# A change to a kernel

A Trainium2 kernel in Tile. Each change is traced through the code before it is run; then its result is given, and at the end why.

## The inputs

From the reference program:

~~~python
D_MODEL = 1024
BATCH = 1
SEQ = 1024
DEPTH = 1
DEC_BATCH = 1
DEC_SEQ = 32
PAST_LEN = 1024
CHUNK = 64
D_ATT = D_MODEL // 2
D_SSM = D_MODEL // 2
D_MIX = D_ATT + D_SSM
N_HEADS = D_ATT // 64
HEAD_DIM = 64
SSM_GROUP = 16
N_SSM_GROUPS = D_SSM // SSM_GROUP
STATE_DIM = 64
Q_BLOCK = 128
EPS = 1e-6
D_IN = 4 * D_ATT + 2 * D_SSM
kernel_name = 'hymba_s5_stickbreaking_stream_step'
~~~

The reference program's inputs, by name, type and shape:

~~~text
x_prompt: float32 [1, 1024, 1024]
x_sample: float32 [1, 32, 1024]
cache_k: float32 [1, 1, 1024, 8, 64]
cache_v: float32 [1, 1, 1024, 8, 64]
state_ssm_re: float32 [1, 1, 32, 64]
state_ssm_im: float32 [1, 1, 32, 64]
ln_g: float32 [1, 1024]
w_in: float32 [1, 1024, 3072]
ssm_a_re: float32 [1, 32, 64]
ssm_a_im: float32 [1, 32, 64]
ssm_log_dt: float32 [1, 32]
ssm_b_re: float32 [1, 32, 64, 16]
ssm_b_im: float32 [1, 32, 64, 16]
ssm_c_re: float32 [1, 32, 16, 64]
ssm_c_im: float32 [1, 32, 16, 64]
ssm_d: float32 [1, 512]
w_glu: float32 [1, 512, 512]
b_glu: float32 [1, 512]
g_att: float32 [1, 512]
g_ssm: float32 [1, 512]
w_out: float32 [1, 1024, 1024]
final_g: float32 [1024]
~~~

## The kernel

This version passes the check below. Parts that the changes do not touch are left out, as marked.

~~~python
import math
from contextlib import ExitStack
import concourse.bass as bass
import concourse.tile as tile
from concourse import mybir
from concourse._compat import with_exitstack
F32 = mybir.dt.float32
F32R = mybir.dt.float32r
BF = mybir.dt.bfloat16
I32 = mybir.dt.int32
AF = mybir.ActivationFunctionType
OP = mybir.AluOpType
D = 1024
TP = 1024
TS = 32
T = TP + TS
H = 8
KT = D // 128
EPS = 1e-6
TC = [(0, 256), (256, 384), (640, 416)]
# ... lines 21 to 26 stand in the diff
CW = 1057
RATIO = (0.55, 1.1, 1.1, 1.1, 1.1, 1.1, 1.1, 0.7)
VIRT = 1500.0
@with_exitstack
def hymba_step(ctx, tc, xT, xn, w_in, ln_g, kcT, vc, w_glu, b_glu, w_out, g_att, g_ssm, final_g,
               prm, h0, bmat, cvec, cbd, dsk, consts_in,
               y_out, kT_out, vT_out, st_out):
    nc = tc.nc
    const = ctx.enter_context(tc.tile_pool(name="const", bufs=1))
    big = ctx.enter_context(tc.tile_pool(name="big", bufs=1))
    wst = ctx.enter_context(tc.tile_pool(name="wst", bufs=2))
    dram = ctx.enter_context(tc.tile_pool(name="dram", bufs=1, space=bass.MemoryType.DRAM))
    psum = ctx.enter_context(tc.tile_pool(name="psum", bufs=1, space=bass.MemoryType.PSUM))
    ctx.enter_context(tc.manual_schedule())
    def pt(tag, n):
        return psum.tile([128, 512], F32, name=tag, tag=tag, bufs=n)
    def p_pj():
        return pt("pj", 2)
# ... lines 45 to 48 left out
    def p_pv():
        return pt("pv", 1)
    def act(out, in_, f=AF.Copy, **kw):
        nc.scalar.activation(out, in_, f, **kw)
    def tt(out, a, b, op, eng=None):
        (eng or nc.vector).tensor_tensor(out, a, b, op)
    def ts(out, a, s1, s2, o1, o2=None, eng=None):
        if o2 is None:
            (eng or nc.vector).tensor_scalar(out, a, s1, None, o1)
        else:
            (eng or nc.vector).tensor_scalar(out, a, s1, s2, o1, o2)
    lng = const.tile([128, KT], F32, name="lng")
    nc.sync.dma_start(lng, ln_g)
    xh = big.tile([128, KT, T], F32R, name="xh")
    xl = big.tile([128, KT, T], F32R, name="xl")
    raw_t, hi_t, lo_t = {}, {}, {}
    NWC = 24
    def w_load(ci):
        r = wst.tile([128, KT // 2, 128], F32, name="w_raw", bufs=1)
        nc.scalar.dma_start(r, w_in[ci // 2][:, KT // 2 * (ci % 2):KT // 2 * (ci % 2 + 1)])
        raw_t[ci] = r
    def w_split(ci, eng=None):
        if ci % 2 == 0:
            hi_t[ci // 2] = wst.tile([128, KT, 128], F32R, name="w_hi")
            lo_t[ci // 2] = wst.tile([128, KT, 128], F32R, name="w_lo")
        c = slice(KT // 2 * (ci % 2), KT // 2 * (ci % 2 + 1))
        h, l = hi_t[ci // 2][:, c], lo_t[ci // 2][:, c]
        act(h, raw_t[ci])
        tt(l, raw_t.pop(ci), h, OP.subtract, eng or nc.gpsimd)
    U0, GS0, Q0 = 0, 4, 8
# ... lines 79 to 85 left out
    mhalf = const.tile([128, 1], F32, name="mhalf")
    nc.vector.memset(mhalf, -0.5)
    gatt = const.tile([128, 4], F32, name="gatt")
    gssm = const.tile([128, 4], F32, name="gssm")
    bglu = const.tile([128, 4], F32, name="bglu")
    rsA = const.tile([128, 9], F32, name="rsA")
    rsS = const.tile([128, 9], F32, name="rsS")
    Q = {}
    def open_pair0():
        p0 = ctx.enter_context(tc.tile_pool(name="p0", bufs=1))
# ... lines 96 to 107 left out
        Q["sqA"] = p0.tile([128, T], F32, name="sqA")
    qB, kB, kL, vS = {}, {}, {}, {}
    kvst = ctx.enter_context(tc.tile_pool(name="kvst", bufs=2))
# ... lines 111 to 122 stand in the diff
        a_ = const.tile([128, 9], F32, name="sums1")
        b_ = const.tile([128, 9], F32, name="sums2")
        nc.vector.memset(s_, 1.0)
        for b in range(9):
            n = min(128, T - 128 * b)
            nc.tensor.matmul(pp[:n, b:b + 1], sq[:, 128 * b:128 * b + n], ones,
                             start=True, stop=True)
        nc.vector.tensor_copy(s_[:, 0:8], pp[:, 0:8])
        nc.vector.tensor_copy(s_[0:TS, 8:9], pp[0:TS, 8:9])
        rsqrt(rs, s_, 1.0 / 512, a_, b_)
    s2 = ExitStack()
    ss = s2.enter_context(tc.tile_pool(name="ss", bufs=1))
    pin = ss.tile([128, 3, 16], F32, name="pin")
    nc.sync.dma_start(pin, prm)
    xTr = xT.rearrange("(k p) t -> p k t", p=128)
    rsx = const.tile([128, T], F32, name="rsx")
    xin = tc.tile_pool(name="xin", bufs=1, side="right")
    xp = xin.__enter__()
    xr = {}
    def x_load(i):
        t0, n = TC[i]
        xr[i] = xp.tile([128, KT, n], F32, name=f"xr{i}")
        for k in range(0, KT, 4):
            nc.sync.dma_start(xr[i][:, k:k + 4], xTr[:, k:k + 4, t0:t0 + n])
    def x_split(i, k):
        t0, n = TC[i]
        c = xh[:, k, t0:t0 + n]
        act(c, xr[i][:, k], scale=lng[:, k:k + 1])
        nc.vector.scalar_tensor_tensor(xl[:, k, t0:t0 + n], xr[i][:, k], lng[:, k:k + 1], c,
# ... lines 152 to 168 stand in the diff
            nc.tensor.matmul(ps[:m, b:b + 1], sq[:, 0, 128 * b:128 * b + m], ones, start=True, stop=True)
            if m < 128:
                nc.vector.tensor_copy(rst[:m, 1, b0 + b:b0 + b + 1], ps[:m, b:b + 1])
                nb_ = b
            else:
                nb_ = b + 1
# ... lines 175 to 187 stand in the diff
        t0, n = TC[0]
        if h == 0:
            xr[0] = xp.tile([128, KT, n], F32, name="xr0")
        nc.scalar.dma_start(xr[0][:, c], xTr[:, c, t0:t0 + n])
# ... lines 192 to 194 left out
    nc.sync.dma_start(ident, consts_in[:, 0:128])
    cst = xp.tile([128, 160], F32, name="cst")
    nc.sync.dma_start(cst, consts_in[:, 128:288])
    nc.sync.dma_start(gatt, g_att)
    nc.sync.dma_start(gssm, g_ssm)
    nc.sync.dma_start(bglu, b_glu)
    nc.vector.memset(rst[:, 1], 1.0)
    for h in range(2):
        raw_t[h] = w0[:, 4 * h:4 * h + 4]
    for h in range(2):
        w_split(h, nc.vector)
        for k in range(4 * h, 4 * h + 4):
# ... lines 207 to 214 stand in the diff
            f[0] -= 1
        while later and later[0][0] <= 0:
            later.pop(0)[1]()
    def proj(ci, evac, bank=p_pj):
        wh, wl = hi_t.pop(ci), lo_t.pop(ci)
        for i, (t0, n) in enumerate(TC):
            ps = bank()
            for k in range(KT):
                for a, b, f in ((wh, xh, 0), (wh, xl, 1), (wl, xh, 2)):
                    nc.tensor.matmul(ps[:, :n], a[:, k], b[:, k, t0:t0 + n],
                                     start=(k == 0 and f == 0), stop=(k == KT - 1 and f == 2))
                if i < 2 and k == 4 and ci + 1 < NWC:
                    w_split(2 * ci + 2 + i)
                if k == 1 and i and 2 * ci + 2 + i < 2 * NWC:
                    w_load(2 * ci + 2 + i)
                yield 3 * (n + 6) / 2.4
                run_later()
            evac(i, t0, n, ps)
        yield 0.0
# ... lines 234 to 237 left out
    def flush():
        while later:
            run_later()
    def split_q(p, st):
        def evac(i, t0, n, ps):
            m = min(n, TP - t0)
            c = slice(t0, t0 + m)
# ... lines 245 to 248 left out
            tt(qa[64:128, c], qo[0:64, :m], qa[0:64, c], OP.subtract)
            tt(qb[0:64, c], qo[64:128, :m], qb[64:128, c], OP.subtract)
            if m < n:
                for hh in range(2):
                    r = slice(64 * hh, 64 * hh + 64)
                    s = 32 * (2 * (p % 2) + hh)
                    act(Q["BDh"][r, p, s:s + 32], qo[r, m:n])
                    tt(Q["BDl"][r, p, s:s + 32], qo[r, m:n], Q["BDh"][r, p, s:s + 32], OP.subtract)
        return evac
    def split_k(p, st):
        def evac(i, t0, n, ps):
            m = min(n, TP - t0)
            c = slice(t0, t0 + m)
            ko = scaled(i, t0, n, ps, st)
            nc.sync.dma_start(kT_out[p * 128:(p + 1) * 128, t0:t0 + n], ko[:, :n])
            ka, kb, kl = Q["K"], kB[p % 2], kL[p % 2]
# ... lines 265 to 274 left out
    def split_v(p, st):
        def evac(i, t0, n, ps):
            vo = scaled(i, t0, n, ps, st)
            nc.sync.dma_start(vT_out[p * 128:(p + 1) * 128, t0:t0 + n], vo[:, :n])
            def fin():
# ... lines 280 to 290 left out
            later.append([5, fin])
        return evac
    def stack_v(dst, src):
        for hh in range(2):
            act(dst[:, :, 192 * hh:192 * hh + 64], src[:, :, 64 * hh:64 * hh + 64])
        for hh in range(2):
            tt(dst[:, :, 64 + 64 * hh:128 + 64 * hh], src[:, :, 64 * hh:64 * hh + 64],
               dst[:, :, 192 * hh:192 * hh + 64], OP.subtract)
    def drain(g):
        for _ in g:
            pass
    def wout_gen():
        for k in range(KT):
            for c in (slice(0, 512), slice(512, 1024)):
                r = wst.tile([128, 512], F32, name="w_raw", bufs=1)
                nc.scalar.dma_start(r, w_out[:, k, c])
                yield 900.0
                act(xh[:, k, c], r)
                tt(xl[:, k, c], r, xh[:, k, c], OP.subtract, nc.gpsimd)
                yield 900.0
    with ExitStack() as s1:
        Y1 = {}
        def open_y1():
            nc.vector.tensor_copy(identb, ident)
            nc.vector.tensor_copy(maskb, cst)
            xin.__exit__(None, None, None)
            y1 = s1.enter_context(tc.tile_pool(name="y1", bufs=1, side="right"))
            Y1["y"] = y1.tile([128, 4, T], F32, name="y_nat")
            Y1["sq"] = y1.tile([128, T], F32, name="sqS")
# ... lines 320 to 331 stand in the diff
            n_p[0] += 1
            return P[:, n_p[0] - 1]
        gp = nc.gpsimd
        def stt(out, a, sc, b_, o1, o2):
            nc.vector.scalar_tensor_tensor(out, a, sc, b_, o1, o2)
        def exp_(out, x, t1, t2):
            ts(t1, x, 1.4426950408889634, MAGIC, OP.mult, OP.add, gp)
            ts(t1, t1, MAGIC, -126.0, OP.subtract, OP.max, gp)
            ts(t1, t1, 127.0, None, OP.min, None, gp)
            ts(t2, t1, -0.693359375, None, OP.mult, None, gp)
            tt(t2, t2, x, OP.add, gp)
            ts(out, t1, 2.12194440e-4, None, OP.mult, None, gp)
            tt(t2, t2, out, OP.add, gp)
            ts(out, t2, 1.0 / 5040, 1.0 / 720, OP.mult, OP.add, gp)
            for i in range(5, -1, -1):
                tt(out, out, t2, OP.mult, gp)
                ts(out, out, 1.0 / math.factorial(i), None, OP.add, None, gp)
            ts(t1, t1, 127.0, 8388608.0, OP.add, OP.mult, gp)
            ki = ss.tile([128, 16], I32, name="ki")
            gp.tensor_copy(ki, t1)
            tt(out, out, ki.bitcast(F32), OP.mult, gp)
        hpi = ss.tile([128, 1], F32, name="hpi")
        nc.vector.memset(hpi, math.pi / 2)
        def sincos(s_out, c_out, u, t1):
# ... lines 356 to 368 stand in the diff
        m8, ph, pl, p8 = pv(), pv(), pv(), pv()
        PWn = ss.tile([128, 16, 9], F32, name="PWn")
        are, aim, ldt = pin[:, 0], pin[:, 1], pin[:, 2]
        dt, mag, ang, fr, fi, w1, w2, w3, phi, den, x1, x2, sn, cs_, ar1 = [pv() for _ in range(15)]
        def params_a():
            exp_(dt, ldt, w1, w2)
            tt(ang, aim, dt, OP.mult, gp)
            ts(w1, ang, 1.0 / (2 * math.pi), MAGIC, OP.mult, OP.add, gp)
            ts(w1, w1, MAGIC, None, OP.subtract, None, gp)
            c1 = 6.28125
            c2 = 0.0019350051879882812
            c3 = 2 * math.pi - c1 - c2
            for c in (c1, c2, c3):
                ts(w2, w1, -c, None, OP.mult, None, gp)
                tt(ang, ang, w2, OP.add, gp)
            ts(phi, ang, 1.0 / (2 * math.pi), 0.5, OP.mult, OP.min, gp)
            ts(phi, phi, -0.5, None, OP.max, None, gp)
            tt(w3, are, dt, OP.mult, gp)
            exp_(mag, w3, w1, w2)
            tt(m8, mag, mag, OP.mult, gp)
            tt(m8, m8, m8, OP.mult, gp)
            tt(m8, m8, m8, OP.mult, gp)
            ts(p8, phi, 8.0, None, OP.mult, None, gp)
            ts(w1, p8, MAGIC, MAGIC, OP.add, OP.subtract, gp)
            tt(p8, p8, w1, OP.subtract, gp)
            ts(ph, p8, MAGIC / 4096, MAGIC / 4096, OP.add, OP.subtract, gp)
# ... lines 395 to 400 stand in the diff
            tt(den, x1, x2, OP.add)
            nc.vector.reciprocal(den, den)
            sincos(sn, cs_, phi, x1)
# ... lines 404 to 410 stand in the diff
                cm(PW[:, 0, :, s + 1:2 * s + 1], PW[:, 1, :, s + 1:2 * s + 1],
# ... lines 412 to 417 stand in the diff
            tt(x2, ai1, aim, OP.mult)
            tt(sn, ai1, are, OP.mult)
            tt(cs_, ar1, aim, OP.mult)
            tt(x1, x1, x2, OP.add)
# ... lines 422 to 477 stand in the diff
                for a in range(4):
# ... lines 479 to 484 stand in the diff
                nc.tensor.matmul(o, W[:, 0, a].rearrange("p j c -> p (j c)"), cb[:, 0, a],
                                 start=True, stop=False)
                nc.tensor.matmul(o, W[:, 1, a].rearrange("p j c -> p (j c)"), cb[:, 1, a],
# ... lines 488 to 493 stand in the diff
               dst[rr, 8 * m:8 * m + 8][:, None, :].to_broadcast([32, 16, 8]), OP.mult)
# ... lines 495 to 506 stand in the diff
            def evac(i, t0, n, ps):
                mm = min(n, TP - t0)
                for a, e, c in ((0, mm, t0 // 8), (mm, n, 129)):
                    if e > a:
                        tt(uj[:, :, c:c + (e - a) // 8], ps[:, a:e].rearrange("p (n j) -> p j n", j=8),
                           rsx[:, t0 + a:t0 + e].rearrange("p (n j) -> p j n", j=8), OP.mult)
                if i == 2:
# ... lines 514 to 528 stand in the diff
                for r in range(2):
                    for g2 in range(2):
                        nc.tensor.matmul(pb[g2 * 64:g2 * 64 + 64, r * NCH:(r + 1) * NCH],
# ... lines 532 to 571 stand in the diff
                for a in (a0, a0 + 1):
                    for g2 in range(2):
                        g = 2 * a + g2
                        o = py[g2][:, (a - a0) * NCH:(a - a0 + 1) * NCH]
                        r = slice(64 * g2, 64 * g2 + 64)
                        nc.tensor.matmul(o, Tg[:, :, g], U[:, g], start=True, stop=False)
                        for ri in range(2):
                            nc.tensor.matmul(o, V[r, ri, a].rearrange("p i c -> p (i c)"),
                                             S[r, ri, a, 0:NCH], start=False, stop=(ri == 1))
# ... lines 581 to 592 stand in the diff
                tg = Y1["g"][:, m, t0:t0 + n]
                act(tg, zo[:, :n], AF.Sigmoid)
                tt(tg, tg, zo[:, :n], OP.mult)
            return evac
        ev = {}
        def at_step(slot, k, f, *a):
# ... lines 599 to 632 stand in the diff
            gl = s1.enter_context(tc.tile_pool(name="gl", bufs=1, side="right"))
            G["p"] = gl
            G["h"] = gl.tile([128, 4, 512], F32R, name="wgh")
            G["l"] = gl.tile([128, 4, 512], F32R, name="wgl")
            for k in range(4):
                wgr = gl.tile([128, 512], F32, name="wgr")
# ... lines 639 to 644 stand in the diff
        YH = {}
        def glu_y(i):
            t0, n = TC[i]
            gl = G["p"]
            yh = gl.tile([128, 4, NM], F32R, name="yh")
            yl = gl.tile([128, 4, NM], F32R, name="yl")
            act(yh[:, :, :n], Y1["y"][:, :, t0:t0 + n])
# ... lines 652 to 657 stand in the diff
                ps = p_z()
                for k in range(4):
                    for f, (a, b) in enumerate(((G["h"], yh), (G["h"], yl), (G["l"], yh))):
                        nc.tensor.matmul(ps[:, :n], a[:, k, m * 128:(m + 1) * 128], b[:, k, :n],
                                         start=(k == 0 and f == 0), stop=(k == 3 and f == 2))
                sg = G["p"].tile([128, NM], F32, name="sg", bufs=2)
                act(sg[:, :n], ps[:, :n], AF.Sigmoid, bias=bglu[:, m:m + 1])
                yv = Y1["y"][:, m, t0:t0 + n]
                tt(yv, yv, sg[:, :n], OP.mult)
                sq = Y1["sq"][:, t0:t0 + n]
                if m == 0:
                    act(sq, yv, AF.Square)
# ... lines 670 to 697 stand in the diff
    qB[1] = at.tile([128, TP], F32R, name="qB1")
    kB[1] = at.tile([128, TP], F32R, name="kB1")
    kL[1] = at.tile([128, TP], F32R, name="kL1")
    vS[1] = at.tile([128, 8, 256], F32R, name="vS1")
    NC_ = 2
    cbuf = [at.tile([128, CW], F32, name=f"cb{i}") for i in range(NC_)]
# ... lines 704 to 707 left out
    flags = set()
# ... lines 709 to 713 left out
    def z_tile(mms, width, dst, mask):
# ... lines 715 to 717 left out
        if mask is not None:
            nc.tensor.matmul(ps[:, width - mask.shape[1]:width], identb, mask, start=False, stop=True)
        act(dst[0], ps[:, :width], AF.Sigmoid, scale=-SC)
        act(dst[1], ps[:, :width], AF.Sigmoid, scale=SC)
    def beta(n):
        if n <= 512:
            return at.tile([128, 512], F32, name="betaS", bufs=2)
        return at.tile([128, CW - 1], F32, name="betaL", bufs=4)
# ... lines 726 to 728 left out
    def s1_unit(p, h, j, out):
        q = Q["A"] if h == 0 else qB[p % 2]
        k = Q["K"] if h == 0 else kB[p % 2]
        r = slice(64 * h, 64 * h + 64)
        nm = 256 * (j + 1)
        fin = None
        for t in (2 * j, 2 * j + 1):
            n = 128 * (t + 1)
            c, be = c_tile(), beta(n if t % 2 else n + 128)
            out.append(be)
            o = CW - 1 - n
            qs = slice(128 * t, 128 * t + 128)
            for s0 in range(0, nm, 512):
# ... lines 742 to 746 left out
                if fin is not None:
                    s1_fin(*fin)
                    fin = None
                yield 2 * (e - s0 + 6) / 2.4 + 55
            fin = c, be, n
# ... lines 752 to 758 left out
        return (at.tile([128, 512], F32R, name="wth", bufs=3), at.tile([128, 512], F32R, name="wtl", bufs=3))
# ... lines 760 to 813 left out
        c, be = c_tile(), beta(CW - 1)
# ... lines 815 to 894 left out
    def pipeline():
# ... lines 896 to 901 left out
        live = []
# ... lines 903 to 907 left out
        for i, u in enumerate(units + [None, None]):
            out = []
            if u is None:
                first = iter(())
                n1 = 0
            elif u[0] == "dec":
                first = decode_s1(u[1], out)
                n1 = 10
            else:
# ... lines 917 to 922 left out
                n1 = 2 * (1 + j // 2)
# ... lines 924 to 986 left out
    def weave(main, fill):
# ... lines 988 to 1003 left out
        for c in main:
# ... lines 1005 to 1010 left out
            while have > 0 and not wait[1]:
# ... lines 1012 to 1015 left out
        while not wait[1]:
            assert step() is not None or wait[1]
# ... lines 1018 to 1039 left out
    with ExitStack() as s4:
        ou = s4.enter_context(tc.tile_pool(name="ou", bufs=2))
# ... lines 1042 to 1045 left out
        O, X, S = {}, {}, {}
# ... lines 1047 to 1055 left out
        def split(b):
            n, _ = blk(b)
            S[b] = ou.tile([128, 8, 128], F32R, name="oh"), ou.tile([128, 8, 128], F32R, name="ol")
# ... lines 1059 to 1065 left out
        for b in range(9):
# ... lines 1067 to 1072 left out
            for hf in range(2):
                cs = slice(512 * hf, 512 * hf + 512)
                for br, rs in ((1, rsS), (0, rsA)):
                    ps = p_z() if br else p_pj()
                    for k in range(4):
                        kk = 4 * br + k
# ... lines 1079 to 1081 left out
                    nc.vector.scalar_tensor_tensor(y[:n, cs], ps[:n], rs[:n, b:b + 1],
                                                   (xx if br else y)[:n, cs], OP.mult, OP.add)
# ... lines 1084 to 1086 left out
            sq = ou.tile([128, D], F32, name="sqy")
            nc.scalar.activation(sq[:n], y[:n], AF.Square, accum_out=s2_[:n, 0:1])
# ... lines 1089 to 1091 left out
def _layout(i):
    import numpy as np
    f = np.float32
    A = {k: np.asarray(v) for k, v in i.items()}
    x = np.concatenate([A["x_prompt"][0], A["x_sample"][0]], 0)
    perm = np.concatenate([m * 128 + np.arange(128).reshape(8, 16).T.reshape(-1) for m in range(4)])
# ... lines 1098 to 1104 left out
    w_in = np.stack([a.reshape(8, 128, 128).transpose(1, 0, 2) for a in order])
    w_glu = A["w_glu"][0][perm][:, perm].reshape(4, 128, 512).transpose(1, 0, 2)
    wo = A["w_out"][0]
    w_out = np.concatenate([wo[:512], wo[512:][perm]], 0).reshape(8, 128, 1024).transpose(1, 0, 2)
    col = lambda a: a.reshape(-1, 128).T
    pair = lambda a: a.reshape(16, 2, 64).transpose(1, 2, 0).reshape(128, 16)
    prm = np.stack([pair(A["ssm_a_re"][0]), pair(A["ssm_a_im"][0]),
                    pair(np.repeat(A["ssm_log_dt"][0][:, None], 64, 1))], 1)
    h0 = np.stack([pair(A["state_ssm_re"][0, 0]), pair(A["state_ssm_im"][0, 0])], 1)
    pairc = lambda a: a.reshape(16, 2, 64, 16).transpose(1, 2, 0, 3).reshape(128, 16, 16)
    bmat = np.stack([pairc(A["ssm_b_re"][0]), pairc(A["ssm_b_im"][0])], 1)
    ct = [A[n][0].transpose(0, 2, 1) for n in ("ssm_c_re", "ssm_c_im")]
    cvec = np.stack([pairc(a) for a in ct], 1)
    cbd = np.zeros((128, 2, 16, 2, 16), f)
    for g2 in range(2):
# ... lines 1120 to 1131 stand in the diff
        "w_glu": w_glu, "b_glu": col(A["b_glu"][0][perm]), "w_out": w_out,
        "g_att": col(A["g_att"][0]), "g_ssm": col(A["g_ssm"][0][perm]), "final_g": A["final_g"],
        "prm": prm, "h0": h0, "bmat": bmat, "cvec": cvec, "cbd": cbd.reshape(128, 2, 16, 32),
        "dsk": dsk, "consts_in": cst,
    }
_OUTS = [("y_out", (T, D)), ("kT_out", (512, T)), ("vT_out", (512, T)), ("st_out", (128, 4, 16))]
def kernel(**inputs):
    import numpy as np
    import concourse.bacc as bacc
    from concourse.bass_utils import run_bass_kernel_spmd
    nc = bacc.Bacc("TRN2", target_bir_lowering=False, num_devices=1)
    arrays, args = {}, []
    for name, a in _layout(inputs).items():
        a = np.ascontiguousarray(a)
        arrays[f"in_{name}"] = a
        args.append(nc.dram_tensor(f"in_{name}", a.shape, mybir.dt.from_np(a.dtype), kind="ExternalInput").ap())
    for name, shape in _OUTS:
        args.append(nc.dram_tensor(name, shape, F32, kind="ExternalOutput").ap())
# ... lines 1150 to 1152 left out
    y, kT, vT, st = (np.asarray(r[n]) for n, _ in _OUTS)
    heads = lambda a, n: a.T.reshape(1, 1, n, 8, 64)
# ... lines 1155 to 1158 left out
    return tuple(np.ascontiguousarray(a) for a in out)
~~~

## The check

Each version is built for the chip and then run in the instruction-level simulator with its race detector on. The run must end, and the outputs must be finite and agree with the reference within bounds. A version can fail by a data race, a semaphore race, a deadlock, NaN or inf, wrong values, a read of memory that it has not written, or a refusal by the build. The simulator fills memory that was never written with NaN and refuses most reads of bytes that still belong to an earlier tile. Tile gives a tile its slot at its first write; tiles of one tag take their slots in the order in which the code first writes them, while other ready work may be reordered; a deadlock over slots is found when the kernel is built.

## Change 1, to the kernel above

~~~diff
--- before.py
+++ after.py
@@ -21,6 +21,12 @@
 NM = 416
 NCH = 133
 NB = 134
+NK = 25
+RSW = (2, 2, 2)
+RSS = (9, 12, 16)
+PST = 18
+TMB = 1
+WAIT = {"W": 2, "U": 8, "b": 2, "S": 2, "glu": 4}
 MAGIC = 12582912.0
 TURN = 6.2831845
 NEG = -1e30
@@ -111,12 +117,13 @@
     ssm_d = [dram.tile([128, T], F32, name=f"ssm_d{m}") for m in range(4)]
     att_d = [dram.tile([128, T], F32, name=f"att_d{m}") for m in range(4)]
     def rsqrt(out, src, inv_n, t1, t2):
-        stt = nc.vector.scalar_tensor_tensor
-        ts(t1, src, inv_n, EPS, OP.mult, OP.add)
-        tt(out, t1, mhalf[:t1.shape[0]].to_broadcast(list(t1.shape)), OP.pow, nc.gpsimd)
-        stt(t2, t1, -0.5, out, OP.mult, OP.mult)
-        tt(t2, t2, out, OP.mult)
-        stt(out, t2, 1.5, out, OP.add, OP.mult)
+        g = nc.gpsimd
+        ts(t1, src, inv_n, EPS, OP.mult, OP.add, g)
+        tt(out, t1, mhalf[:t1.shape[0]].to_broadcast(list(t1.shape)), OP.pow, g)
+        tt(t2, out, out, OP.mult, g)
+        tt(t2, t2, t1, OP.mult, g)
+        ts(t2, t2, -0.5, 1.5, OP.mult, OP.add, g)
+        tt(out, out, t2, OP.mult, g)
     def sums(rs, sq):
         pp = p_tr()
         s_ = const.tile([128, 9], F32, name="sums")
@@ -152,17 +159,19 @@
                                        OP.mult, OP.subtract)
     def x_sq(i):
         act(xr[i], xr[i], AF.Square)
-    def x_add(i):
-        sq = xr[i]
-        for h in (4, 2, 1):
-            tt(sq[:, 0:h], sq[:, 0:h], sq[:, h:2 * h], OP.add)
     rsc = const.tile([128, 9], F32, name="rsc")
     rst = const.tile([128, 2, 9], F32, name="rst")
     def x_rs(i):
         t0, n = TC[i]
         sq = xr[i]
+        x_sq(i)
+        yield 1
+        for h in (4, 2, 1):
+            tt(sq[:, 0:h], sq[:, 0:h], sq[:, h:2 * h], OP.add)
+            yield 1
         nb = (n + 127) // 128
         b0 = t0 // 128
+        yield RSW[i]
         ps = p_tr()
         for b in range(nb):
             m = min(128, n - 128 * b)
@@ -175,13 +184,15 @@
         nc.vector.tensor_copy(rst[:, 1, b0:b0 + nb_], ps[:, :nb_])
         c = slice(b0, b0 + nb)
         rsqrt(rsc[:, c], rst[:, 1, c], 1.0 / D, rst[:, 0, c], rst[:, 1, c])
+        yield 6
         pb = p_tr()
         for b in range(nb):
             m = min(128, n - 128 * b)
             nc.tensor.matmul(pb[:, 128 * b:128 * b + m], rsc[:m, b0 + b:b0 + b + 1].to_broadcast([m, 128]),
                              ident[:m, :m], start=True, stop=True)
         act(rsx[:, t0:t0 + n], pb[:, :n])
-    w0 = xp.tile([128, KT, 128], F32, name="w0")
+        done.add(f"rs{i}")
+    w0 = ss.tile([128, KT, 128], F32, name="w0", tag="U", bufs=2)
     for h in range(2):
         c = slice(4 * h, 4 * h + 4)
         nc.sync.dma_start(w0[:, c], w_in[0][:, c])
@@ -207,8 +218,29 @@
             x_split(0, k)
     for k in range(KT):
         x_split(1, k)
-    x_sq(0)
-    x_add(0)
+    tasks, done = [], set()
+    now = [0]
+    def spawn(g):
+        tasks.append([0, g])
+    def tick():
+        now[0] += 1
+        for t in list(tasks):
+            w = t[0]
+            if (w not in done) if isinstance(w, str) else (w > now[0]):
+                continue
+            try:
+                w = next(t[1])
+            except StopIteration:
+                tasks.remove(t)
+                continue
+            t[0] = w if isinstance(w, str) else now[0] + w
+    def p_c():
+        n_b[0] += 1
+        return p_pv() if n_b[0] % 3 == 2 else p_pj()
+    def after(f, m):
+        if m >= 0:
+            yield f"{f}{m}"
+    n_b = [0]
     later = []
     def run_later():
         for f in list(later):
@@ -320,12 +352,12 @@
             Y1["g"] = y1.tile([128, 4, T], F32, name="tgs")
         h0t = ss.tile([128, 2, 16], F32, name="h0t")
         nc.sync.dma_start(h0t, h0)
-        bm = ss.tile([128, 2, 16, 16], F32, name="bm", tag="E")
+        bm = ss.tile([128, 2, 16, 16], F32, name="bm", tag="Y")
         nc.sync.dma_start(bm, bmat)
         dst = ss.tile([128, 32], F32, name="dst")
         nc.sync.dma_start(dst, dsk)
-        kidx = ss.tile([128, NB], F32, name="kidx")
-        nc.sync.dma_start(kidx, consts_in[:, 288:288 + NB])
+        kidx = ss.tile([128, NK], F32, name="kidx")
+        nc.sync.dma_start(kidx, consts_in[:, 288:288 + NK])
         P = ss.tile([128, 24, 16], F32, name="P")
         n_p = [0]
         def pv():
@@ -356,13 +388,17 @@
             act(s_out, u, AF.Sin, scale=TURN)
             stt(t1, u, -1.0, u, OP.mult, OP.min)
             act(c_out, t1, AF.Sin, scale=TURN, bias=hpi)
-        def cm(ore, oim, ar, ai, br, bi, t, eng=None):
-            tt(ore, ar, br, OP.mult, eng)
-            tt(t, ai, bi, OP.mult, eng)
-            tt(ore, ore, t, OP.subtract, eng)
-            tt(oim, ar, bi, OP.mult, eng)
-            tt(t, ai, br, OP.mult, eng)
-            tt(oim, oim, t, OP.add, eng)
+        def cms(ore, oim, ar, ai, br, bi, t, eng=None, conj=False):
+            for o, a, b, c, d, f in ((ore, ar, br, ai, bi, conj), (oim, ar, bi, ai, br, not conj)):
+                tt(o, a, b, OP.mult, eng)
+                yield
+                tt(t, c, d, OP.mult, eng)
+                yield
+                tt(o, o, t, OP.add if f else OP.subtract, eng)
+                yield
+        def cm(*a):
+            for _ in cms(*a):
+                pass
         PW = ss.tile([128, 2, 16, 9], F32, name="PW")
         bb = ss.tile([128, 2, 16, 16], F32, name="bb")
         fin = ss.tile([128, 4, 16], F32, name="fin")
@@ -395,6 +431,7 @@
             tt(pl, p8, ph, OP.subtract, gp)
             gp.memset(PW[:, 0, :, 0:1], 1.0)
             gp.memset(PW[:, 1, :, 0:1], 0.0)
+            done.add("pa")
         def params_b():
             tt(x1, are, are, OP.mult)
             tt(x2, aim, aim, OP.mult)
@@ -404,7 +441,7 @@
             tt(PW[:, 0, :, 1], mag, cs_, OP.mult)
             tt(PW[:, 1, :, 1], mag, sn, OP.mult)
         def params_c():
-            t9 = ss.tile([128, 16, 8], F32, name="t9")
+            t9 = ss.tile([128, 16, 8], F32, name="t9", tag="Ms")
             for s in (1, 2, 4):
                 br = PW[:, 0, :, s:s + 1].to_broadcast([128, 16, s])
                 bi = PW[:, 1, :, s:s + 1].to_broadcast([128, 16, s])
@@ -412,6 +449,7 @@
                    PW[:, 0, :, 1:s + 1], PW[:, 1, :, 1:s + 1], br, bi, t9[:, :, :s], gp)
             ts(PWn, PW[:, 1], -1.0, None, OP.mult, None, gp)
         def params_d():
+            yield "pb"
             ai1 = PW[:, 1, :, 1]
             ts(ar1, PW[:, 0, :, 1], -1.0, None, OP.add)
             tt(x1, ar1, are, OP.mult)
@@ -422,56 +460,93 @@
             tt(x2, sn, cs_, OP.subtract)
             tt(fr, x1, den, OP.mult)
             tt(fi, x2, den, OP.mult)
-            tb = ss.tile([128, 16, 16], F32, name="tb", tag="rot_t")
+            tb = ss.tile([128, 16, 16], F32, name="tb", tag="tW")
             frb = fr[:, :, None].to_broadcast([128, 16, 16])
             fib = fi[:, :, None].to_broadcast([128, 16, 16])
-            cm(bb[:, 0], bb[:, 1], bm[:, 0], bm[:, 1], frb, fib, tb)
-        M = {}
-        def s_rot(m):
-            g = slice(4 * m, 4 * m + 4)
-            rot = ss.tile([128, 2, 4, NB], F32, name="rot", bufs=2)
-            u = ss.tile([128, 4, NB], F32, name="rot_v")
-            v = ss.tile([128, 4, NB], F32, name="rot_t")
-            sb = [128, 4, NB]
+            for _ in cms(bb[:, 0], bb[:, 1], bm[:, 0], bm[:, 1], frb, fib, tb):
+                yield 1
+            done.add("pd")
+        M = {m: {} for m in range(4)}
+        RT = ss.tile([128, 2, 16, NK], F32, name="RT")
+        def angles():
+            u = ss.tile([128, 16, NK], F32, name="ang_u", tag="bst")
+            v = ss.tile([128, 16, NK], F32, name="ang_v", tag="W")
+            sb = [128, 16, NK]
             kb = kidx[:, None, :].to_broadcast(sb)
-            tt(v, kb, p8[:, g][:, :, None].to_broadcast(sb), OP.mult)
+            yield "pa"
+            tt(v, kb, p8[:, :, None].to_broadcast(sb), OP.mult)
+            yield 1
             ts(v, v, MAGIC, MAGIC, OP.add, OP.subtract)
-            tt(u, kb, ph[:, g][:, :, None].to_broadcast(sb), OP.mult)
+            yield 1
+            tt(u, kb, ph[:, :, None].to_broadcast(sb), OP.mult)
+            yield 1
             tt(u, u, v, OP.subtract)
-            tt(v, kb, pl[:, g][:, :, None].to_broadcast(sb), OP.mult)
+            yield 1
+            tt(v, kb, pl[:, :, None].to_broadcast(sb), OP.mult)
+            yield 1
             tt(u, u, v, OP.add)
+            yield 1
             ts(u, u, 0.5, -0.5, OP.min, OP.max)
-            sincos(rot[:, 1], rot[:, 0], u, v)
-            M[m] = {"rot": rot}
+            yield 1
+            sincos(RT[:, 1], RT[:, 0], u, v)
+            params_b()
+            done.add("pb")
+            yield 2
+            params_c()
+            done.add("pc")
         def s_tables(m):
-            e = nc.gpsimd
+            z = M[m]
             g = slice(4 * m, 4 * m + 4)
             cb = ss.tile([128, 2, 4, 32], F32, name="cb")
             nc.sync.dma_start(cb, cbd[:, :, g])
-            ts(cb[:, 1], cb[:, 1], -1.0, None, OP.mult)
             cv = ss.tile([128, 2, 4, 16], F32, name="cv")
             nc.sync.dma_start(cv, cvec[:, :, g])
-            ts(cv[:, 1], cv[:, 1], -1.0, None, OP.mult)
-            W = ss.tile([128, 2, 4, 8, 16], F32, name="W")
-            V = ss.tile([128, 2, 4, 8, 16], F32, name="V", bufs=2)
-            t = ss.tile([128, 4, 8, 16], F32, name="tW", tag="rot_t")
+            yield "pb"
+            yield from after("S", m - 1)
+            rot = z["rot"] = ss.tile([128, 2, 4, NB], F32, name="rot", bufs=2)
             tv = ss.tile([128, 4, 8, 16], F32, name="tV")
             sh = [128, 4, 8, 16]
+            far = [RT[:, r, g, 16:24][:, :, :, None].to_broadcast(sh) for r in range(2)]
+            near = [RT[:, r, g, 0:16][:, :, None, :].to_broadcast(sh) for r in range(2)]
+            ro = [rot[:, r, :, 0:128].rearrange("p q (a b) -> p q a b", b=16) for r in range(2)]
+            cm(ro[0], ro[1], far[0], far[1], near[0], near[1], tv, gp)
+            gp.tensor_copy(rot[:, :, :, 128], RT[:, :, g, 24])
+            gp.tensor_copy(rot[:, :, :, 129:NB], RT[:, :, g, 0:5])
+            dec = z["dec"] = ss.tile([128, 4, NB], F32, name="dec")
+            gp.tensor_copy(dec, m8[:, g][:, :, None].to_broadcast([128, 4, NB]))
+            gp.memset(dec[:, :, 0:1], 0.0)
+            gp.memset(dec[:, :, 129:130], 0.0)
+            done.add(f"rot{m}")
+            ts(cb[:, 1], cb[:, 1], -1.0, None, OP.mult, None, gp)
+            ts(cv[:, 1], cv[:, 1], -1.0, None, OP.mult, None, gp)
+            yield "pd"
+            yield from after("T", m - 1)
+            W = ss.tile([128, 2, 4, 8, 16], F32, name="W")
+            t = ss.tile([128, 4, 8, 16], F32, name="tW")
             pr = PW[:, 0, g, 0:8][:, :, ::-1][:, :, :, None].to_broadcast(sh)
             pi = PW[:, 1, g, 0:8][:, :, ::-1][:, :, :, None].to_broadcast(sh)
             xr_ = bb[:, 0, g][:, :, None, :].to_broadcast(sh)
             xi_ = bb[:, 1, g][:, :, None, :].to_broadcast(sh)
-            cm(W[:, 0], W[:, 1], pr, pi, xr_, xi_, t)
+            for _ in cms(W[:, 0], W[:, 1], pr, pi, xr_, xi_, t):
+                yield 1
+            z.update(cb=cb, W=W)
+            done.add(f"W{m}")
+            yield from after("Y", m - 2)
+            V = z["V"] = ss.tile([128, 2, 4, 8, 16], F32, name="V", bufs=2)
             pr = PW[:, 0, g, 1:9][:, :, ::-1][:, :, :, None].to_broadcast(sh)
             pi = PWn[:, g, 1:9][:, :, ::-1][:, :, :, None].to_broadcast(sh)
             xr_ = cv[:, 0][:, :, None, :].to_broadcast(sh)
             xi_ = cv[:, 1][:, :, None, :].to_broadcast(sh)
-            cm(V[:, 0], V[:, 1], pr, pi, xr_, xi_, tv, e)
-            M[m].update(cb=cb, W=W, V=V)
+            for _ in cms(V[:, 0], V[:, 1], pr, pi, xr_, xi_, tv, gp):
+                yield 1
+            done.add(f"V{m}")
         def s_mats(m):
             z = M[m]
-            W = z["W"]
-            cb = z["cb"]
+            yield f"W{m}"
+            yield WAIT["W"]
+            yield from after("S", m - 1)
+            yield from after("Y", m - TMB)
+            W, cb = z["W"], z["cb"]
             WT = ss.tile([128, 2, 4, 128], F32, name="WT")
             for r in range(2):
                 pp = p_tr()
@@ -479,6 +554,7 @@
                     nc.tensor.transpose(pp[:, a * 128:(a + 1) * 128],
                                         W[:, r, a].rearrange("p j c -> p (j c)"), ident)
                 act(WT[:, r], pp.rearrange("p (a b) -> p a b", a=4))
+                yield 1
             pm = p_tr()
             for a in range(4):
                 o = pm[:, a * 32:(a + 1) * 32]
@@ -488,6 +564,7 @@
                                  start=False, stop=True)
             Ms = ss.tile([128, 16, 8], F32, name="Ms")
             act(Ms, pm[:, :128].rearrange("p (g c) -> p c g", c=16))
+            yield 1
             dd = ss.tile([128, 16, 8], F32, name="dd")
             rr = slice(96, 128)
             tt(dd[rr], ident[rr, 112:128][:, :, None].to_broadcast([32, 16, 8]),
@@ -495,12 +572,13 @@
             tt(Ms[rr], Ms[rr], dd[rr], OP.add)
             md = dram.tile([128, 128], F32, name="md", bufs=2)
             nc.sync.dma_start(md, Ms.rearrange("p c g -> p (c g)"))
-            Tm = ss.tile([128, 8, 128], F32, name="Tm")
+            Tm = ss.tile([128, 8, 128], F32, name="Tm", bufs=TMB)
             nc.gpsimd.memset(Tm, 0.0)
             mdr = md.rearrange("(d c) n -> c d n", c=16)
             for j in range(8):
                 nc.sync.dma_start(Tm[16 * j:16 * j + 16, 0:8 - j], mdr[:, j:8])
             z.update(WT=WT, Tm=Tm)
+            done.add(f"T{m}")
         def u_evac(m):
             uj = ss.tile([128, 8, NCH], F32, name="uj", bufs=2)
             nc.gpsimd.memset(uj[:, :, 128:129], 0.0)
@@ -514,15 +592,24 @@
                     ud = dram.tile([8, 128, NCH], F32, name="ud", bufs=4)
                     nc.sync.dma_start(ud.rearrange("j p n -> p j n"), uj)
                     UD[m] = ud
+                    done.add(f"u{m}")
             return evac
         UD = {}
         def u_load(m):
+            yield f"u{m}"
+            yield from after("Y", m - 2)
+            yield 2
             U = ss.tile([128, 8, NCH], F32, name="U", bufs=2)
             nc.sync.dma_start(U, UD[m].rearrange("j (c g) n -> (j c) g n", g=8))
             M[m]["U"] = U
+            done.add(f"U{m}")
         def s_states(m):
             z = M[m]
-            U, WT, rot = z["U"], z["WT"], z["rot"]
+            yield f"T{m}"
+            yield f"U{m}"
+            yield from after("Y", m - 1)
+            yield WAIT["U"]
+            U, WT, rot, dec = z["U"], z["WT"], z["rot"], z["dec"]
             b = ss.tile([128, 2, 4, NB], F32, name="bst")
             for a in range(4):
                 pb = p_z()
@@ -532,40 +619,37 @@
                                          WT[:, r, a, g2 * 64:g2 * 64 + 64], U[:, 2 * a + g2],
                                          start=True, stop=True)
                 act(b[:, :, a, 1:NB], pb[:, :2 * NCH].rearrange("p (r n) -> p r n", r=2))
-            g = slice(4 * m, 4 * m + 4)
-            dec = ss.tile([128, 4, NB], F32, name="dec")
-            nc.vector.tensor_copy(dec, m8[:, g][:, :, None].to_broadcast([128, 4, NB]))
-            nc.vector.memset(dec[:, :, 0:1], 0.0)
-            nc.vector.memset(dec[:, :, 129:130], 0.0)
+                yield 1
             E = ss.tile([128, 2, 4, NB], F32, name="E")
-            t = ss.tile([128, 4, NB], F32, name="rot_t")
+            t = ss.tile([128, 4, NB], F32, name="st_t")
             n1 = slice(1, NB)
-            c, s = rot[:, 0, :, n1], rot[:, 1, :, n1]
-            br, bi = b[:, 0, :, n1], b[:, 1, :, n1]
-            tt(E[:, 0, :, n1], br, c, OP.mult)
-            tt(t[:, :, n1], bi, s, OP.mult)
-            tt(E[:, 0, :, n1], E[:, 0, :, n1], t[:, :, n1], OP.add)
-            tt(E[:, 1, :, n1], bi, c, OP.mult)
-            tt(t[:, :, n1], br, s, OP.mult)
-            tt(E[:, 1, :, n1], E[:, 1, :, n1], t[:, :, n1], OP.subtract)
-            nc.vector.memset(E[:, :, :, 0:1], 0.0)
-            for r in range(2):
-                nc.vector.tensor_copy(E[:, r, :, 129], h0t[:, r, 4 * m:4 * m + 4])
+            gp.memset(E[:, :, :, 0:1], 0.0)
+            yield WAIT["b"]
+            for _ in cms(E[:, 0, :, n1], E[:, 1, :, n1], rot[:, 0, :, n1], rot[:, 1, :, n1],
+                         b[:, 0, :, n1], b[:, 1, :, n1], t[:, :, n1], None, True):
+                yield 1
+            nc.vector.tensor_copy(E[:, :, :, 129], h0t[:, :, 4 * m:4 * m + 4])
             for r in range(2):
                 nc.vector.tensor_tensor_scan(E[:, r].rearrange("p a n -> p (a n)"),
                                              dec.rearrange("p a n -> p (a n)"),
                                              E[:, r].rearrange("p a n -> p (a n)"), 0.0,
                                              OP.mult, OP.add)
-            cm(b[:, 0], b[:, 1], E[:, 0], E[:, 1], rot[:, 0], rot[:, 1], t)
-            for r in range(2):
-                nc.vector.tensor_copy(fin[:, r, 4 * m:4 * m + 4], b[:, r, :, 128])
-                nc.vector.tensor_copy(fin[:, 2 + r, 4 * m:4 * m + 4], b[:, r, :, 133])
+                yield 1
+            for _ in cms(b[:, 0], b[:, 1], E[:, 0], E[:, 1], rot[:, 0], rot[:, 1], t):
+                yield 1
+            f4 = fin.rearrange("p (s r) g -> p s r g", r=2)
+            for i_, n in ((0, 128), (1, 133)):
+                gp.tensor_copy(f4[:, i_, :, 4 * m:4 * m + 4], b[:, :, :, n])
             z["S"] = b
+            done.add(f"S{m}")
         def s_out(m):
             z = M[m]
+            yield f"S{m}"
+            yield f"V{m}"
+            yield WAIT["S"]
             U, Tm, V, S = z["U"], z["Tm"], z["V"], z["S"]
             Tg = Tm.rearrange("p i (c g) -> p (i c) g", g=8)
-            Y = ss.tile([128, 8, NCH], F32, name="Y", tag="E")
+            Y = ss.tile([128, 8, NCH], F32, name="Y")
             Yv = Y.rearrange("p (a h) n -> p h a n", h=2)
             for a0 in (0, 2):
                 py = [p_z(), p_z()]
@@ -581,12 +665,14 @@
                 for g2 in range(2):
                     act(Yv[:, g2, a0:a0 + 2], py[g2][:, :2 * NCH].rearrange("p (g n) -> p g n", g=2),
                         AF.Gelu_apprx_tanh)
+                yield 1
             yd = dram.tile([128, 8, NCH], F32, name="yd", bufs=2)
             nc.sync.dma_start(yd, Y)
-            yj = ss.tile([128, 8, NCH], F32, name="uj", bufs=2)
+            yj = ss.tile([128, 8, NCH], F32, name="yj", tag="uj", bufs=2)
             nc.sync.dma_start(yj, yd.rearrange("(i c) g n -> (c g) i n", c=16))
             nc.gpsimd.tensor_copy(Y1["y"][:, m, 0:TP].rearrange("p (n i) -> p i n", i=8), yj[:, ::-1, 0:128])
             nc.gpsimd.tensor_copy(Y1["y"][:, m, TP:T].rearrange("p (n i) -> p i n", i=8), yj[:, ::-1, 129:133])
+            done.add(f"Y{m}")
         def gs_evac(m):
             def evac(i, t0, n, ps):
                 zo = scaled(i, t0, n, ps, kvst)
@@ -599,34 +685,28 @@
             ev.setdefault((slot, k), []).append((f, a))
         def slot(i, g):
             for k, _ in enumerate(g):
+                tick()
                 for f, a in ev.pop((i, k), []):
                     f(*a)
             assert not [e for e in ev if e[0] == i], ev
         for k in range(KT):
             at_step(0, k + 1, x_split, 2, k)
-        at_step(0, 8, x_sq, 1)
-        at_step(0, 8, x_add, 1)
-        at_step(0, 9, params_b)
-        at_step(0, 9, params_c)
-        at_step(0, 10, x_rs, 0)
-        at_step(0, 12, x_sq, 2)
-        at_step(0, 12, x_add, 2)
-        at_step(0, 20, x_rs, 1)
-        at_step(0, 21, params_d)
-        at_step(1, 2, x_rs, 2)
+        for i in range(3):
+            at_step(0, RSS[i], spawn, x_rs(i))
+        at_step(0, PST, spawn, angles())
+        at_step(0, PST, spawn, params_d())
         params_a()
         at_step(1, 8, open_y1)
-        at_step(1, 8, s_rot, 0)
-        at_step(1, 10, s_tables, 0)
+        at_step(0, 23, spawn, s_tables(0))
         for m in range(4):
-            at_step(m + 2, 0, u_load, m)
-            at_step(m + 2, 2, s_mats, m)
-            at_step(m + 2, 8, s_states, m)
+            at_step(m + 1, 0, spawn, u_load(m))
+            at_step(m + 1, 0, spawn, s_mats(m))
+            at_step(m + 1, 1, spawn, s_states(m))
             if m < 3:
-                at_step(m + 2, 12, s_rot, m + 1)
-                at_step(m + 2, 14, s_tables, m + 1)
-            at_step(m + 3, 6, s_out, m)
+                at_step(m + 2, 0, spawn, s_tables(m + 1))
+            at_step(m + 2, 0, spawn, s_out(m))
         def open_glu():
+            yield "Y3"
             nc.sync.dma_start(st_out, fin)
             s2.close()
             open_pair0()
@@ -639,6 +719,8 @@
                 nc.sync.dma_start(wgr, w_glu[:, k])
                 act(G["h"][:, k], wgr)
                 tt(G["l"][:, k], wgr, G["h"][:, k], OP.subtract)
+                yield 1
+            done.add("G")
         def lag(f):
             return lambda *a: later.append([6, lambda: f(*a)])
         G = {}
@@ -652,6 +734,9 @@
             tt(yl[:, :, :n], Y1["y"][:, :, t0:t0 + n], yh[:, :, :n], OP.subtract)
             YH[i] = yh, yl
         def glu(i):
+            yield "G" if i == 0 else f"glu{i - 1}"
+            glu_y(i)
+            yield WAIT["glu"]
             t0, n = TC[i]
             yh, yl = YH[i]
             for m in range(4):
@@ -670,28 +755,35 @@
                 else:
                     act(sg[:, :n], yv, AF.Square)
                     tt(sq, sq, sg[:, :n], OP.add, nc.gpsimd)
-        def ssm_gate(m):
-            yv = Y1["y"][:, m]
-            nc.vector.scalar_tensor_tensor(yv, yv, gssm[:, m:m + 1], Y1["g"][:, m], OP.mult, OP.mult)
-            nc.sync.dma_start(ssm_d[m], yv)
-        at_step(6, 18, open_glu)
-        at_step(7, 4, glu_y, 0)
-        at_step(7, 16, glu, 0)
-        at_step(7, 18, glu_y, 1)
-        at_step(8, 10, glu, 1)
-        at_step(8, 12, glu_y, 2)
-        at_step(9, 4, glu, 2)
-        at_step(9, 20, lambda: sums(rsS, Y1["sq"]))
-        for m in range(4):
-            at_step(10, 4 + 4 * m, ssm_gate, m)
+                yield 2
+            done.add(f"glu{i}")
+        def ssm_gate():
+            yield "glu2"
+            for m in range(4):
+                yv = Y1["y"][:, m]
+                nc.vector.scalar_tensor_tensor(yv, yv, gssm[:, m:m + 1], Y1["g"][:, m], OP.mult, OP.mult)
+                nc.sync.dma_start(ssm_d[m], yv)
+                yield 2
+            sums(rsS, Y1["sq"])
+        at_step(6, 0, spawn, open_glu())
+        for i in range(3):
+            at_step(6, 0, spawn, glu(i))
+        at_step(6, 0, spawn, ssm_gate())
+        def until(f):
+            while f not in done:
+                assert tasks
+                tick()
         slot(0, proj(U0, lag(u_evac(0)), p_z))
         for m in range(1, 4):
-            slot(m, proj(U0 + m, u_evac(m)))
+            slot(m, proj(U0 + m, u_evac(m), p_c))
         for m in range(4):
-            slot(4 + m, proj(GS0 + m, gs_evac(m)))
+            slot(4 + m, proj(GS0 + m, gs_evac(m), p_c))
+        until("G")
         slot(8, proj(Q0, split_q(0, kvst)))
         slot(9, proj(Q0 + 1, split_k(0, kvst)))
         slot(10, proj(Q0 + 2, split_v(0, kvst)))
+        while tasks:
+            tick()
         flush()
     s3 = ctx.enter_context(ExitStack())
     at = s3.enter_context(tc.tile_pool(name="at", bufs=1))
@@ -1120,12 +1212,12 @@
         cbd[64 * g2:64 * g2 + 64, :, :, g2] = cvec[64 * g2:64 * g2 + 64]
     dsk = np.zeros((128, 32), f)
     dsk[112:128] = A["ssm_d"][0].reshape(32, 16).T
-    cst = np.zeros((128, 288 + NB), f)
+    cst = np.zeros((128, 288 + NK), f)
     cst[:, 0:128] = np.eye(128)
     r = np.arange(128)
     cst[:, 128:256] = np.where(r[None, :] >= r[:, None], NEG, 0.0)
     cst[:, 256:288] = np.where(r[None, :32] >= (r % 32)[:, None], NEG, 0.0)
-    cst[:, 288:] = np.concatenate([np.arange(129), np.arange(5)])
+    cst[:, 288:] = np.concatenate([np.arange(16), 16 * np.arange(9)])
     return {
         "xT": x.T, "xn": x, "w_in": w_in, "ln_g": col(A["ln_g"][0]),
         "kcT": A["cache_k"][0, 0].reshape(1024, 512).T, "vc": A["cache_v"][0, 0].reshape(1024, 512),
~~~

### Trace

1. The diff, hunk by hunk.
- Constants: `NK = 25`, `RSW`, `RSS = (9, 12, 16)`, `PST`, `TMB`, `WAIT`.
- `rsqrt`: all on GpSimd, Newton step reordered.
- `x_rs`: becomes a generator with `x_sq(i)` and the adds inside; yields of 1, `RSW[i]` and 6; `done.add(f"rs{i}")`. `w0` moves to pool `ss`, tag `U`.
- `tasks`, `spawn`, `tick`, `p_c`, `after` are added; `run_later` stays.
- Tags: `bm` to `Y`, `kidx` to width 25, `t9` to `Ms`, `tb` to `tW`.
- `cms` with `conj`; `cm` drives it.
- `s_rot` goes; `angles` and `RT` build a coarse and a fine table, and `s_tables` multiplies them into `rot` and fills `dec`.
- `s_mats`, `u_load`, `s_states`, `s_out`, `open_glu`, `glu`, `ssm_gate` become generators with named waits.
- `slot` calls `tick()` at each step; steps are rescheduled; `p_c` supplies banks from slot 1 on.
- `_layout`: 25 index columns.

2. `rsqrt`. t1 = x/n + eps and out = t1^-0.5. Then t2 = out·out, times t1, then `-0.5, 1.5`, and out·t2 gives y(1.5 - 0.5xy²). In `x_rs`, `src` and `t2` are both `rst[:, 1, c]`; `src` is read by the first instruction, before t2 is written. All printed operands are in SBUF, so GpSimd may take them. In `sums`, `a_` and `b_` are distinct. The call in the last phase is left out, so nothing is concluded about its scratch operands.

3. `cms`. Without `conj`: ore = ar·br - ai·bi, oim = ar·bi + ai·br. With `conj`, a = rot = (c, s), b = (br, bi): ore = c·br + s·bi, oim = c·bi - s·br. The removed lines computed br·c + bi·s and bi·c - br·s, so the values agree.

4. Rotation tables. `kidx` holds 0..15 and then 0, 16, ..., 128, that is 16 + 9 = 25 columns, equal to `NK`. `far` takes columns 16..23 (0 to 112), `near` takes 0..15, and ro is [128, 4, 8, 16], so column 16a + b gets angle 16a + b. Column 128 takes RT column 24 (128). Columns 129..133 take RT 0..4, five columns. This equals the former `arange(129), arange(5)`, up to rounding.

5. Step numbers of a `proj` generator. Each chunk i yields once per k, eight times, so yields 0..7 belong to chunk 0, 8..15 to chunk 1, 16..23 to chunk 2, and yield 24 is the `yield 0.0`. `slot` does `tick()` and then the events of step k; the generator is then resumed and first calls `run_later()`.

6. When does `u_evac(0)` run for chunk 0 in slot 0? The call is `slot(0, proj(U0, lag(u_evac(0)), p_z))`. After step 7 the generator resumes, calls `run_later()`, and `evac` appends `[6, ...]`. The counter becomes 5 after step 8, 4 after 9, 3 after 10, 2 after 11, 1 after 12, 0 after 13. So the evacuation is issued after step 13 and before step 14. It reads `rsx[:, t0 + a:t0 + e]`, here columns 0..255.

7. Who writes `rsx[:, 0:256]`, and when? Only `act(rsx[:, t0:t0 + n], pb[:, :n])` at the end of `x_rs(0)`. Its spawn is at step 9, after that step's tick. `now` is k + 1 in slot 0.
- Step 10: `x_sq(0)`, yield 1.
- Steps 11, 12, 13: the adds for h = 4, 2, 1, each with yield 1.
- Step 14: `nb` and `b0`, then `yield RSW[i]` = 2.
- Step 16: `ps`, the copy into `rst`, `rsqrt`, then `yield 6`.
- Step 22: the broadcast matmuls and the write of `rsx[:, 0:256]`.
The read of step 6 is issued after step 13, nine steps ahead of the write.

8. Could the model of the steps be off by some amount? The removed schedule checks it. There `x_rs(0)` ran whole at step 10, before 13. Chunk 1 was appended after step 15, ran after 21, and `x_rs(1)` was at 20. Chunk 2 was appended after 23, there is no `run_later` after 24, and it ran after slot 1 step 5, with `x_rs(2)` at step 2. All three sat just ahead of their readers, so the count stands, and the gap in the new version is far larger than an off-by-one.

9. Does anything hold the reader back? `done.add(f"rs{i}")` is set, but no printed line yields `rs0` or tests it. `lag` appends a plain counter of 6, and `run_later` looks only at counters. `tick` holds only entries of `tasks`, and the evacuation is in `later`. Tile derives dependencies from the order of tracing, so a read traced before the first write gets no edge from that write. The write would be held behind the read instead.

10. The other chunks. `x_rs(1)`: spawn 12, square 13, adds 14 to 16, yield of 2 at 17, sums at 19, then 6 more, which is `now` = 26, slot 1 step 0. Its evacuation is issued after slot 0 step 21, so it also reads `rsx[:, 256:640]` unwritten. `x_rs(2)`: spawn 16, square 17, adds 18 to 20, 21, sums at 23 (`now` 24), write at `now` 30, slot 1 step 4. Its evacuation comes after step 5, so chunk 2 is in order. `open_y1` at slot 1 step 8 closes `xin` only after that.

11. Squaring in place against the splits: `x_split(2, k)` runs at steps 1..8, `x_sq(2)` at 17; `x_split(0, ...)` and `x_split(1, ...)` come before slot 0. Those are in order.

12. PSUM in the generators. `s_mats`, `s_states`, `s_out` and `x_rs` each evacuate a bank before their next yield, so no task holds a bank over a tick. `p_c` alternates `pj` and `pv`, each at most 416 columns, one bank. No fault is visible there.

13. Tags in `ss`. `ang_v` (tag `W`) is last read in `sincos`, before `pb`; `s_tables(0)` waits for `pb` and `pd` before it writes `W`. `bm` (tag `Y`) is last read before `pd`, and `s_out(0)` comes after `S0`. `w0` shares tag `U`; its two splits are issued before slot 0. These close.

14. Weighing. The reads of `rsx` in steps 6, 7 and 10 happen on every schedule, since the order of tracing is fixed by step counts. `rsx` is a `const` tile with no earlier write in the printed code, so those bytes were never written when chunk 0 is evacuated. NaN in the outputs would be only the later consequence, and the read itself should be met first. The forecast is a failure by a read of unwritten memory.

Verdict before the run: it reads memory that it has not written, or goes out of bounds (chance of passing: 5 in 100).

### Result

The version deadlocked.

~~~text
DeadlockException: Deadlock detected!
Tile cb_849 (needed by I-850, InstDMACopy from kernel.py::501) is waiting for a slot of tag 'cb' (without tag= or offset=, a tile's tag is its name) of pool 'ss' (bufs=1); all of that tag's slots are held by cb_668.
Tile w_raw_915 (needed by I-916, InstDMACopy from kernel.py::74) is waiting for a slot of tag 'w_raw' (without tag= or offset=, a tile's tag is its name) of pool 'wst' (bufs=1); all of that tag's slots are held by w_raw_771.
Tile tr_944 (needed by I-945, InstMatmult from kernel.py::561) is waiting for a slot of tag 'tr' (without tag= or offset=, a tile's tag is its name) of pool 'psum' (bufs=2); all of that tag's slots are held by tr_923, tr_933.
If the tiles on a line above must be live at the same time, raise bufs= for their tag or give some of them another tag.
  line 1242, in kernel: with tile.TileContext(nc) as tc:
~~~

## Trying a fix

`s_tables(2)` allocates `cb_849` at slot 3 step 1; `s_mats(1)` reads `cb_668` only at step 12, in I-945. On in-order queues, behind I-850 on sync stand the `yd`/`yj` DMAs; GpSimd waits there in `s_out(0)`, so the next `w_split` cannot free `w_raw_771`. I-916 (`w_raw_915`) then holds the ScalarE copies that free `tr_923` and `tr_933`, and I-945 gets no `tr_944`. The load placed before `after("S", m - 1)` sets this off; `cv` has the same slip. A repair must allocate both after their former readers; S(m-1) follows T(m-1) and V(m-1). More buffers would cost space. Separately, steps 6, 7 and 10 hold: `RSS` brings two `rsx` writes too late. Spawns at 0 and 8 write at 13 and 21.

~~~diff
--- before.py
+++ after.py
@@ -24,5 +24,5 @@
 NK = 25
 RSW = (2, 2, 2)
-RSS = (9, 12, 16)
+RSS = (0, 8, 16)
 PST = 18
 TMB = 1
@@ -498,10 +498,10 @@
             z = M[m]
             g = slice(4 * m, 4 * m + 4)
+            yield "pb"
+            yield from after("S", m - 1)
             cb = ss.tile([128, 2, 4, 32], F32, name="cb")
             nc.sync.dma_start(cb, cbd[:, :, g])
             cv = ss.tile([128, 2, 4, 16], F32, name="cv")
             nc.sync.dma_start(cv, cvec[:, :, g])
-            yield "pb"
-            yield from after("S", m - 1)
             rot = z["rot"] = ss.tile([128, 2, 4, NB], F32, name="rot", bufs=2)
             tv = ss.tile([128, 4, 8, 16], F32, name="tV")
~~~

Each `cb` and `cv` now follows every traced reader of its predecessor, so the ring over sync, GpSimd, ScalarE and TensorE opens. No buffer is added. `rsx` chunks 0 and 1 are written in ticks 13 and 21, just before the lagged reads; chunk 2 keeps its margin. The squares still follow their splits. The margin of the `rsx` order is zero steps, and the left-out `rsqrt` call or a later pool could hide another fault. Chance of passing: 72 in 100.

The patched version passed the check.

The run confirms that the build orders and the outputs agree, on the simulator, not on a chip. Neither hunk was tested alone. The patch cures the fault for the check. It gives up loading `cb` and `cv` ahead of `S(m - 1)` and the later start of the sums of chunks 0 and 1. "A repair must allocate both after their former readers" is too strong: `bufs=2` for both tags is another possible repair. It was not tried, and the printed lines do not show whether the space is there. V before S rests on tick counts, not on a wait.

## Why change 1 failed

The deciding rule, from the message and the code: a slot is freed by all its accessors, and an in-order queue must not wait on one stuck behind it. Before the change, `s_mats` stood at step 2 and `s_tables` for the next m at step 14 of the same slot. For `rsx`, the rule is that a read traced before the first write gets no edge from it.

On a chip. The build stops while the instructions are being ordered, so no program exists and nothing reaches a chip.

The trace in hindsight. Step 13 stopped short. What it says of its tags holds, but it checked only `W`, `Y` and `U` and never visited `cb`, whose DMA precedes `yield "pb"` and every `after`. That a generator's waits covered all its tiles was assumed. Counting ticks as step 7 did would have shown it: `s_mats(1)` waits for `W1`, and from there its `pm` reads are six ticks away.

Step 12 asked only whether a task keeps a bank over a tick in the traced order. It did not ask whether the evacuating `act` could sit behind a blocked `nc.scalar.dma_start`. Its "alternates" is also loose: `p_c` takes `pv` for one bank in three. Step 1 has `p_c` in use from slot 1 on, but it serves only slots 1 to 7. Neither slip bears on the deadlock.

The counts of steps 6, 7 and 10 hold: in the failing version the evacuations of chunks 0 and 1 are traced before `rsx` is written. No run showed that fault, since the build stopped first, and the patched version no longer has it. Step 14 ranked it first, although a slot cycle stops the build before any read.

To carry over. When fixed steps become generators with waits, check for each tag, with its number of buffers, that the first write that needs a slot again, DMA included, is traced after the last access to the tile that held it. If it is not, follow the in-order queues behind that write to see whether they hold up that access.
